# A change to a kernel

A Trainium2 kernel in Tile for eight cores. Each change is traced through the code before it is run; then its result is given, and at the end why.

## The reference

~~~python
import jax, jax.numpy as jnp
from jax import lax
import numpy as np
D_MODEL = 1024
BATCH = 1
SEQ = 1024
DEPTH = 1
CHUNK = 64
Q_BLOCK = 128
HEAD_DIM = 64
FOX_HEADS = 8
SB_HEADS = 8
FOX_WIDTH = FOX_HEADS * HEAD_DIM
SB_WIDTH = SB_HEADS * HEAD_DIM
MIX_WIDTH = FOX_WIDTH + SB_WIDTH
IN_SPLITS = (FOX_WIDTH, FOX_WIDTH, FOX_WIDTH, FOX_WIDTH, FOX_HEADS,
             SB_WIDTH, SB_WIDTH, SB_WIDTH, SB_WIDTH)
IN_WIDTH = 4 * FOX_WIDTH + FOX_HEADS + 4 * SB_WIDTH
DEEPNORM_ALPHA = (2.0 * DEPTH) ** 0.25
DEEPNORM_BETA = (8.0 * DEPTH) ** -0.25
LN_EPS = 1e-5
kernel_name = "hybrid_fox_stickbreaking_deepnorm_adaln"
def _layer_norm(x, gain=None, bias=None):
    xf = x.astype(jnp.float32)
    mu = jnp.mean(xf, axis=-1, keepdims=True)
    var = jnp.mean(jnp.square(xf - mu), axis=-1, keepdims=True)
    y = (xf - mu) * lax.rsqrt(var + LN_EPS)
    if gain is not None:
        y = y * gain.astype(jnp.float32) + bias.astype(jnp.float32)
    return y
def _split_columns(h):
    outs, off = [], 0
    for w in IN_SPLITS:
        outs.append(h[..., off:off + w])
        off += w
    return outs
def _to_heads(t, n_heads):
    b, s, _ = t.shape
    return t.reshape(b, s, n_heads, HEAD_DIM).transpose(0, 2, 1, 3)
def _from_heads(t):
    b, h, s, d = t.shape
    return t.transpose(0, 2, 1, 3).reshape(b, s, h * d)
def _fox_block(q, k, v, f_q, f_k, q_pos, k_pos):
    scale = HEAD_DIM ** -0.5
    s = jnp.einsum('bhqd,bhkd->bhqk', q, k).astype(jnp.float32) * scale
    s = s + (f_q[..., :, None] - f_k[..., None, :])
    causal = k_pos[None, :] <= q_pos[:, None]
    s = jnp.where(causal, s, -jnp.inf)
    p = jax.nn.softmax(s, axis=-1)
    return jnp.einsum('bhqk,bhkd->bhqd', p.astype(v.dtype), v)
def _stick_breaking_block(q, k, v, q_pos, k_pos):
    scale = HEAD_DIM ** -0.5
    z = jnp.einsum('bhqd,bhkd->bhqk', q, k).astype(jnp.float32) * scale
    strict = k_pos[None, :] < q_pos[:, None]
    log_beta = jax.nn.log_sigmoid(z)
    log_keep = jnp.where(strict, jax.nn.log_sigmoid(-z), 0.0)
    later = lax.cumsum(log_keep, axis=3, reverse=True) - log_keep
    w = jnp.where(strict, jnp.exp(log_beta + later), 0.0)
    return jnp.einsum('bhqk,bhkd->bhqd', w.astype(v.dtype), v)
def setup_float32(seed: int = 0) -> dict:
    key = jax.random.key(0)
    ks = jax.random.split(key, 16)
    x = jax.random.normal(ks[0], (BATCH, SEQ, D_MODEL), jnp.float32)
    c = jax.random.normal(ks[1], (BATCH, D_MODEL), jnp.float32)
    w_ada = jax.random.normal(ks[2], (DEPTH, D_MODEL, 3 * D_MODEL), jnp.float32) * (0.5 * D_MODEL ** -0.5)
    b_ada = 0.02 * jax.random.normal(ks[3], (DEPTH, 3 * D_MODEL), jnp.float32)
    col_scale = []
    for idx, w in enumerate(IN_SPLITS):
        is_value = idx in (2, 6)
        col_scale.append(jnp.full((w,), DEEPNORM_BETA if is_value else 1.0, jnp.float32))
    col_scale = jnp.concatenate(col_scale)
    w_in = jax.random.normal(ks[4], (DEPTH, D_MODEL, IN_WIDTH), jnp.float32) * (D_MODEL ** -0.5) * col_scale
    b_f = 2.0 + 0.5 * jax.random.normal(ks[5], (DEPTH, FOX_HEADS), jnp.float32)
    w_out = jax.random.normal(ks[6], (DEPTH, MIX_WIDTH, D_MODEL), jnp.float32) * (MIX_WIDTH ** -0.5) * DEEPNORM_BETA
    ln_g = 1.0 + 0.02 * jax.random.normal(ks[7], (DEPTH, D_MODEL), jnp.float32)
    ln_b = 0.02 * jax.random.normal(ks[8], (DEPTH, D_MODEL), jnp.float32)
    return {"x": x, "c": c, "w_ada": w_ada, "b_ada": b_ada, "w_in": w_in, "b_f": b_f,
            "w_out": w_out, "ln_g": ln_g, "ln_b": ln_b}
def reference_float32(x, c, w_ada, b_ada, w_in, b_f, w_out, ln_g, ln_b):
    dtype = x.dtype
    seq = x.shape[1]
    n_blocks = seq // Q_BLOCK
    pos = jnp.arange(seq, dtype=jnp.int32)
    for layer in range(DEPTH):
        mod = jax.nn.silu(c) @ w_ada[layer] + b_ada[layer]
        shift = mod[:, :D_MODEL]
        scale = mod[:, D_MODEL:2 * D_MODEL]
        gate = mod[:, 2 * D_MODEL:]
        u = (_layer_norm(x) * (1.0 + scale[:, None, :].astype(jnp.float32))
             + shift[:, None, :].astype(jnp.float32)).astype(dtype)
        h = u @ w_in[layer]
        fq, fk, fv, fg, ff, sq, sk, sv, sg = _split_columns(h)
        log_f = jax.nn.log_sigmoid(ff.astype(jnp.float32) + b_f[layer].astype(jnp.float32))
        f_cum = jnp.cumsum(log_f, axis=1).transpose(0, 2, 1)
        fq, fk, fv = _to_heads(fq, FOX_HEADS), _to_heads(fk, FOX_HEADS), _to_heads(fv, FOX_HEADS)
        sq, sk, sv = _to_heads(sq, SB_HEADS), _to_heads(sk, SB_HEADS), _to_heads(sv, SB_HEADS)
        fox_out, sb_out = [], []
        for i in range(n_blocks):
            qs, ke = i * Q_BLOCK, (i + 1) * Q_BLOCK
            q_pos, k_pos = pos[qs:ke], pos[:ke]
            fox_out.append(_fox_block(fq[:, :, qs:ke], fk[:, :, :ke], fv[:, :, :ke],
                                      f_cum[:, :, qs:ke], f_cum[:, :, :ke], q_pos, k_pos))
            sb_out.append(_stick_breaking_block(sq[:, :, qs:ke], sk[:, :, :ke], sv[:, :, :ke],
                                                q_pos, k_pos))
        y_fox = _from_heads(jnp.concatenate(fox_out, axis=2)) * jax.nn.silu(fg)
        y_sb = _from_heads(jnp.concatenate(sb_out, axis=2)) * jax.nn.silu(sg)
        y = jnp.concatenate([y_fox, y_sb], axis=-1) @ w_out[layer]
        resid = DEEPNORM_ALPHA * x.astype(jnp.float32) + gate[:, None, :].astype(jnp.float32) * y.astype(jnp.float32)
        x = _layer_norm(resid, ln_g[layer], ln_b[layer]).astype(dtype)
    return x
_drawn_inputs = setup_float32
def setup_float32(seed=0):
    import zlib
    import numpy as np
    out = dict(_drawn_inputs(seed))
    spreads = {}
    factors = {'b_ada': 8.0, 'b_f': 64.0, 'ln_g': 8.19, 'ln_b': 8.56}
    for name, (base, spread) in spreads.items():
        noise = np.random.default_rng([zlib.crc32(name.encode()), seed]).standard_normal(out[name].shape)
        drawn = base * np.exp(spread * noise) if base else spread * noise
        out[name] = __import__('jax').numpy.asarray(drawn.astype(out[name].dtype))
    for name, factor in factors.items():
        out[name] = (out[name] * factor).astype(out[name].dtype)
    return out
def setup_inputs():
    return {k: jnp.asarray(v).astype(jnp.bfloat16) for k, v in setup_float32(0).items()}
def reference(**inputs):
    out = reference_float32(**{k: v.astype(jnp.float32) for k, v in inputs.items()})
    return jax.tree.map(lambda v: v.astype(jnp.bfloat16), out)
~~~

## The kernel

This version passes the check below.

~~~python
import contextlib
from concourse import mybir
import concourse.bass as bass
from concourse import dve_ops
from concourse.libnrt import PhysicalAddress, get_dma_mask_from_physical, logical_to_physical_core_id
F32 = mybir.dt.float32
BF = mybir.dt.bfloat16
AF = mybir.ActivationFunctionType
ALU = mybir.AluOpType
ALPHA = 2.0 ** 0.25
EPS = 1e-5
NEG = -1e30
GROUPS = [list(range(8))]
PIECES = [(0, 512), (512, 768), (768, 1024)]
def input_shard_spec():
    cores = ("core_a", "core_b", "hbm")
    return {"c": (None, cores), "w_ada": (None, cores, None), "x": (None, cores, None)}
def kernel(tc, ins, outs):
    nc = tc.nc
    ET = mybir.EngineType
    with contextlib.ExitStack() as es:
        sb = es.enter_context(tc.sbuf_pool(name="sb", bufs=1))
        pa = es.enter_context(tc.psum_pool(name="pa", bufs=2))
        pb = es.enter_context(tc.psum_pool(name="pb", bufs=3))
        pc = es.enter_context(tc.psum_pool(name="pc", bufs=1))
        es.enter_context(tc.manual_schedule(engines={ET.PE, ET.Activation, ET.DVE, ET.SP, ET.Pool}))
        _body(tc, nc, ins, outs[0], sb, pa, pb, pc, es)
def _body(tc, nc, ins, out, sb, pa, pb, pc, es):
    x, c, w_ada, b_ada = ins["x"], ins["c"], ins["w_ada"], ins["b_ada"]
    w_in, b_f, w_out = ins["w_in"], ins["b_f"], ins["w_out"]
    ln_g, ln_b = ins["ln_g"], ins["ln_b"]
    V, A, G, PE, SP = nc.vector, nc.scalar, nc.gpsimd, nc.tensor, nc.sync
    def T(shape, dt, name):
        return sb.tile(shape, dt, name=name)
    def PA(name, dt=F32):
        return pa.tile([128, 2, 512], dt, name=name, tag="A")
    def PB(name, dt=F32):
        return pb.tile([128, 512], dt, name=name, tag="B")
    def PC(name, dt=F32):
        return pc.tile([128, 512], dt, name=name, tag="C")
    def after(ins_, on):
        tc.add_manual_dep(ins_.ins, on.ins.name,
                          mybir.DependencyInfo(mybir.DependencyClass.Sync, mybir.DependencyReason.DATA), reason="queue order")
    def mm(out_, lhsT, rhs, start, stop=True, skip=False, **kw):
        return PE.matmul(out_, lhsT=lhsT, rhs=rhs, start=start, stop=stop, skip_group_check=skip, **kw)
    ccol = T([128, 1], BF, "ccol")
    A.dma_start(out=ccol[:], in_=c[0:1, :].rearrange("o p -> p o"))
    xm = T([128, 1024], BF, "xm")
    for i in range(2):
        SP.dma_start(out=xm[:, i * 512:(i + 1) * 512], in_=x[0, :, i * 512:(i + 1) * 512])
    wa = T([128, 3072], BF, "wa")
    A.dma_start(out=wa[:, 1024:2048], in_=w_ada[0, :, 1024:2048])
    bada = T([24, 128], BF, "bada")
    A.dma_start(out=bada[:], in_=b_ada[0].rearrange("(t p) -> t p", p=128))
    W = T([128, 8, 513], BF, "W")
    goff = {0: (0, 2056), 1: (512, 2568), 2: (1536, 3592), 3: (1024, 3080)}
    def loadw(g, eng, id_):
        return [eng.dma_start(
            out=W[:, :, g * 128 + s * 64: g * 128 + (s + 1) * 64],
            in_=w_in[0, :, bass.ds(id_ * 64 + goff[g][s], 64)].rearrange("(t p) c -> p t c", p=128)) for s in range(2)]
    pid = SP.partition_id()
    loadw(3, SP, pid)
    SP.dma_start(out=W[:, :, 512:513], in_=w_in[0, :, bass.ds(pid + 2048, 1)].rearrange("(t p) c -> p t c", p=128))
    loadw(0, SP, pid)
    pieces = []
    for i, (a0, a1) in enumerate(PIECES):
        R = (a1 - a0) // 8
        nt = 128 // R
        pieces.append(dict(i=i, a0=a0, a1=a1, w=a1 - a0, h=a0 // 512, nj=a1 // 128, R=R, nt=nt, cw=1024 // nt,
                           Y=T([128, a1 - a0], BF, f"Y{i}"), ya=T([128, 8, R], BF, f"ya{i}"),
                           gat=T([128, 8, 1024 // nt], BF, f"gat{i}")))
    allcol = T([128, 8, 8], F32, "allcol")
    allsh = T([128, 8, 8], F32, "allsh")
    xd = nc.dram_tensor("xd", [8, 128, 1024], BF)
    allgate = T([128, 8, 8], F32, "allgate")
    uT = [T([128, 8, 2, 128], BF, f"uT{h}") for h in range(4)]
    gat2 = T([128, 8, 256], BF, "gatx")
    gat3 = T([128, 8, 512], BF, "gaty")
    gat4 = T([128, 8, 256], BF, "gatz")
    bufs = [allcol, allgate] + uT + [p["ya"] for p in pieces] + [p["gat"] for p in pieces] + [gat2, gat3, gat4, allsh, xd]
    SH, XD = len(bufs) - 2, len(bufs) - 1
    idb = T([128, 128], BF, "idb")
    G.memset(idb[:], 0.0)
    G.affine_select(idb[:], idb[:], pattern=[[-1, 128]], compare_op=ALU.not_equal, fill=1.0, base=0, channel_multiplier=1)
    mh = T([128, 1], F32, "mh")
    G.memset(mh[:], -0.5)
    cx = es.enter_context(tc.collective(replica_groups=GROUPS, shared_outs=[b_[:] for b_ in bufs], sems=len(bufs) + 1))
    def exchange(k, src, **pat):
        n_ = cx.remote_dma_broadcast_einops(bufs[k][:] if not 2 <= k < 6 else bufs[k][:].rearrange("p r t s -> p r (t s)"),
                                            src, remote_sem=cx.sems[k], **pat)
        return lambda: cx.wait_inc(cx.sems[k], n_, acquire=[bufs[k][:]])
    wrm = T([128, 512], BF, "wrm")
    V.memset(wrm[:], 0.0)
    qa = T([128, 1024], BF, "qa")
    ka = T([128, 1024], BF, "ka")
    qf = T([128, 1024], BF, "qf")
    kf = T([128, 1024], BF, "kf")
    qs = T([128, 1024], BF, "qs")
    ks = T([128, 1024], BF, "ks")
    VV = T([128, 8, 128], BF, "VV")
    for t_ in (ks[0:64, :], qf[64:128, :], kf[64:128, :]):
        V.memset(t_, 0.0)
    def warm(n, name):
        d_ = PA(name)[:, 0, :]
        for _ in range(n):
            mm(d_, wrm[:, 0:128], wrm[:], True)
    th = T([128, 1], F32, "th")
    cs = T([128, 1], BF, "cs")
    A.activation(th[:], ccol[:], AF.Tanh, scale=0.5)
    ones64 = T([128, 64], BF, "ones64")
    G.memset(ones64[:], 1.0)
    selS = T([128, 8, 32], BF, "selS")
    G.memset(selS[:], 1.0)
    G.affine_select(selS[:], selS[:], pattern=[[1, 8], [-1, 32]], compare_op=ALU.is_gt, fill=0.0, base=0, channel_multiplier=0)
    ML = T([128, 8, 128], BF, "ML")
    NL = T([128, 8, 128], BF, "NL")
    ctri = T([128, 128], F32, "ctri")
    onesf = T([128, 128], F32, "onesf")
    idf = T([128, 128], F32, "idf")
    selN = T([128, 128], BF, "selN")
    for t_, v_ in ((ML, 0.0), (NL, 0.0)):
        G.memset(t_[:].rearrange("p a b -> p (a b)").bitcast(F32), v_)
    for t_, v_ in ((ctri, 1.0), (onesf, 1.0), (idf, 0.0)):
        G.memset(t_[:], v_)
    G.memset(selN[64:96, :], 0.0)
    G.memset(selN[96:128, :], 1.0)
    st = T([128, 2, 6], F32, "st")
    mv = T([128, 2], F32, "mv")
    for i in range(2):
        V.bn_stats(st[:, i, :], xm[:, i * 512:(i + 1) * 512])
    V.scalar_tensor_tensor(cs[:], th[:], 1.0, ccol[:], op0=ALU.add, op1=ALU.mult)
    V.bn_aggr(mv[:], st[:].rearrange("p a b -> p (a b)"))
    ve1 = T([128, 1], F32, "ve1")
    rs1 = T([128, 1], F32, "rs1")
    V.tensor_scalar(ve1[:], mv[:, 1:2], EPS, None, op0=ALU.add)
    G.tensor_tensor(rs1[:], ve1[:], mh[:], op=ALU.pow)
    pm = PC("pm")
    for j in range(8, 16):
        mm(pm[:, j:j + 1], wa[:, j * 128:(j + 1) * 128], cs[:], j == 8, skip=True)
    warm(2, "warmt")
    nmr = T([128, 1], F32, "nmr")
    xn = T([128, 1024], BF, "xn")
    xnT = [T([128, 256], BF, f"xnT{h}") for h in range(4)]
    V.scalar_tensor_tensor(nmr[:], mv[:, 0:1], -1.0, rs1[:], op0=ALU.mult, op1=ALU.mult)
    A.activation(xn[:, 512:1024], xm[:, 512:1024], AF.Identity, bias=nmr[:, 0:1], scale=rs1[:, 0:1])
    V.tensor_scalar(xn[:, 0:256], xm[:, 0:256], mv[:, 0:1], rs1[:, 0:1], op0=ALU.subtract, op1=ALU.mult)
    colS, colH, colG = (T([128, 8], F32, f"col{k}") for k in range(3))
    colop = V.tensor_scalar(colS[:], pm[:, 8:16], 0.5, None, op0=ALU.mult)
    V.tensor_scalar(xn[:, 256:512], xm[:, 256:512], mv[:, 0:1], rs1[:, 0:1], op0=ALU.subtract, op1=ALU.mult)
    rcv_col = exchange(0, colS[:], repeat="R p f -> S p R f")
    rcv_u = []
    for h in range(4):
        tp = PB(f"tp{h}", BF)
        for t in range(2):
            PE.transpose(tp[:, t * 128:(t + 1) * 128], xn[:, (h * 2 + t) * 128:(h * 2 + t + 1) * 128], idb[:])
        ev = V.tensor_copy(xnT[h][:], tp[:, 0:256])
        rcv_u.append(exchange(2 + h, xnT[h][:], repeat="R p f -> S p R f"))
        if h == 0:
            after(SP.dma_start(out=wa[:, 0:1024], in_=w_ada[0, :, 0:1024]), ev)
    tpc = PC("tpc", BF)
    PE.transpose(tpc[:, 0:24], bada[:], idb[0:24, 0:24])
    bT = T([128, 24], F32, "bT")
    V.tensor_copy(bT[:], tpc[:, 0:24])
    def xrows():
        xf = xd.rearrange("r p c -> (r p) c")
        for p in pieces:
            R, cw = p["R"], p["cw"]
            for e in range(p["nt"]):
                SP.dma_start(out=p["xr"][e * R:(e + 1) * R, :], in_=xf[bass.ds(pid * R + p["a0"], R), e * cw:(e + 1) * cw])
    rcv_col()
    for r_ in rcv_u:
        r_()
    msum = T([128, 16], F32, "msum")
    V.tensor_reduce(msum[:, 8:16], allcol[:].rearrange("p r j -> p j r"), axis=mybir.AxisListType.X, op=ALU.add)
    sc1 = T([128, 8], F32, "sc1")
    V.scalar_tensor_tensor(sc1[:], msum[:, 8:16], 1.0, bT[:, 8:16], op0=ALU.add, op1=ALU.add)
    shT = T([128, 8], BF, "shT")
    Wm = T([128, 8, 513], BF, "Wm")
    def scalew(lo, hi, ts=range(8)):
        return [V.tensor_scalar(Wm[:, t, lo:hi], W[:, t, lo:hi], sc1[:, t:t + 1], None, op0=ALU.mult) for t in ts]
    bias = T([128, 3], F32, "bias")
    def biasof(gk):
        bp = PC(f"bp{gk}")
        for t in range(8):
            mm(bp[:, 0:1], W[:, t, gk * 128:(gk + 1) * 128], shT[:, t:t + 1], t == 0, t == 7)
        V.tensor_copy(bias[:, gk:gk + 1], bp[:, 0:1])
    warm(5, "warm1")
    scalew(384, 513)
    scq = scalew(0, 128)
    for ins_ in loadw(1, SP, pid):
        after(ins_, scq[4])
    bfc = T([128, 1], BF, "bfc")
    SP.dma_start(out=bfc[:], in_=b_f[0:1, bass.ds(pid, 1)].to_broadcast([128, 1]))
    marks = {}
    wo = T([128, 8, 1024], BF, "wo")
    lng, lnb = {}, {}
    for p in pieces:
        i, R, nt, cw = p["i"], p["R"], p["nt"], p["cw"]
        p["xr"] = T([128, cw], BF, f"xr{i}")
        if R not in lng:
            lng[R] = T([128, cw], BF, f"lng{R}")
            lnb[R] = T([128, cw], BF, f"lnb{R}")
    wv = w_out[0].rearrange("(s r d) c -> s d r c", s=2, d=64)
    def late():
        after(SP.dma_start(out=wa[:, 2048:3072], in_=w_ada[0, :, 2048:3072]), marks["colH"])
        loadw(2, SP, pid)
        SP.dma_start(out=wo[0:64, :, :], in_=wv[0])
    def later():
        after(SP.dma_start(out=wo[64:128, :, :], in_=wv[1]), marks["colG"])
        for R in lng:
            nt, cw = 128 // R, 1024 * R // 128
            for e in range(nt):
                SP.dma_start(out=lng[R][e * R:(e + 1) * R, :], in_=ln_g[0:1, e * cw:(e + 1) * cw].to_broadcast([R, cw]))
                SP.dma_start(out=lnb[R][e * R:(e + 1) * R, :], in_=ln_b[0:1, e * cw:(e + 1) * cw].to_broadcast([R, cw]))
    def shift():
        V.tensor_reduce(msum[:, 0:8], allsh[:].rearrange("p r j -> p j r"), axis=mybir.AxisListType.X, op=ALU.add)
        V.tensor_tensor(shT[:], msum[:, 0:8], bT[:, 0:8], op=ALU.add)
    vb = T([128, 129], F32, "vb")
    qs8 = T([128, 1], F32, "qs8")
    def biases():
        bp = PC("bp")
        for t in range(8):
            mm(bp[:, 0:129], shT[:, t:t + 1].to_broadcast([128, 128]), W[:, t, 384:513], t == 0, skip=True)
        for t in range(8):
            mm(bp[:, 132:133], W[:, t, 0:128], shT[:, t:t + 1], False, skip=True)
        V.tensor_copy(vb[:], bp[:, 0:129])
        V.tensor_copy(bias[:, 0:1], bp[:, 132:133])
        V.tensor_scalar(qs8[:], bias[:, 0:1], 0.125, None, op0=ALU.mult)
    mF = T([128, 128], BF, "mF")
    mS = T([128, 128], BF, "mS")
    idn = T([128, 128], BF, "idn")
    hA = T([128, 128], BF, "hA")
    hB = T([128, 128], BF, "hB")
    ntri = T([128, 128], BF, "ntri")
    pairM = {R: T([128, 128], F32, f"pairM{R}") for R in lng}
    pairN = {R: T([128, 128], F32, f"pairN{R}") for R in lng}
    epc = {R: T([128, 1], F32, f"epc{R}") for R in lng}
    V.memset(qs[0:64, :], 0.0)
    for R, m_ in epc.items():
        V.memset(m_[:], EPS / (ALPHA * ALPHA) * 1024 * R / 128)
    zer = T([128, 8], F32, "zer")
    V.memset(zer[:], 0.0)
    nlx = T([128, 8], F32, "nlx")
    V.memset(nlx[:, 0:1], 0.0)
    V.memset(ML[:, :, 98:101], -1.0)
    V.memset(NL[:, :, 96:98], 1.0)
    for t_, v_ in [(idn, 0.0), (hA, 0.0), (hB, 0.0), (mF, 0.0), (mS, 0.0), (ntri, -1.0)] + [(m_, 0.0) for m_ in pairM.values()]:
        V.memset(t_[:], v_)
    ks8 = ks[0:32, :].rearrange("p (b k) -> p b k", b=8)
    G.affine_select(ks8, ks8, pattern=[[-1, 8], [0, 128]], compare_op=ALU.not_equal, fill=-1.0, base=0, channel_multiplier=1)
    G.affine_select(ctri[:], ctri[:], pattern=[[1, 128]], compare_op=ALU.is_ge, fill=0.0, base=0, channel_multiplier=-1)
    G.affine_select(idn[:], idn[:], pattern=[[-1, 128]], compare_op=ALU.not_equal, fill=-1.0, base=0, channel_multiplier=1)
    G.affine_select(selN[96:128, :], selN[96:128, :], pattern=[[0, 128]], compare_op=ALU.is_ge, fill=0.0, base=-2, channel_multiplier=1)
    G.affine_select(selN[96:128, :], selN[96:128, :], pattern=[[0, 128]], compare_op=ALU.is_ge, fill=0.0, base=4, channel_multiplier=-1)
    tpre = T([128, 1], F32, "tpre")
    A.activation(tpre[:], mh[:], AF.Softplus)
    BIG, SM, HU = 1e25, 1e-10, 1e12
    pm2 = PC("pm2")
    def shiftcol():
        for j in range(8):
            mm(pm2[:, j:j + 1], wa[:, j * 128:(j + 1) * 128], cs[:], j == 0, skip=True)
        marks["colH"] = V.tensor_scalar(colH[:], pm2[:, 0:8], 0.5, None, op0=ALU.mult)
        return exchange(SH, colH[:], repeat="R p f -> S p R f")
    def put(t_, base, cm, fill, op=ALU.not_equal, step=1):
        G.affine_select(t_, t_, pattern=[[step, 128]], compare_op=op, fill=fill, base=base, channel_multiplier=cm)
    put(hA[0:64, :], 0, -2, BIG)
    put(hA[0:64, :], -1, -2, 1.0)
    put(hB[0:64, :], 1, 2, -HU, ALU.is_ge, -1)
    put(hB[0:64, :], -1, -2, -SM)
    put(hA[64:128, :], 0, -2, 1.0)
    put(hA[64:128, :], -1, -2, BIG)
    put(hB[64:128, :], -1, -2, -HU, ALU.is_ge, 1)
    put(hB[64:128, :], -1, -2, -SM)
    vp = [PB(f"vp{b}") for b in range(3)]
    def vmm(ts):
        for sti in range(8):
            b, i = divmod(sti, 3)
            for t in ts:
                mm(vp[b][:, i * 129:(i + 1) * 129], uT[t // 2][:, sti, t % 2, :], Wm[:, t, 384:513], t == 0 and i == 0, skip=True)
    QK0 = PA("qk0")
    def qk0(ts):
        for t in ts:
            for h in range(2):
                mm(QK0[:, h, :], Wm[:, t, 0:128], uT[t // 2][:, 4 * h:4 * h + 4, t % 2, :], t == 0, t == 7)
    def scaleact(lo, hi, ts):
        for t in ts:
            A.activation(Wm[:, t, lo:hi], W[:, t, lo:hi], AF.Identity, scale=sc1[:, t:t + 1])
    negb = T([128, 1], F32, "negb")
    for tq in range(4):
        vmm(range(2 * tq, 2 * tq + 2))
        if tq == 2:
            shiftcol()()
            late()
        qk0(range(2 * tq, 2 * tq + 2))
    scalew(128, 256, range(4))
    scaleact(128, 256, range(4, 8))
    shift()
    biases()
    V.scalar_tensor_tensor(negb[:], bfc[:], -1.0, vb[:, 128:129], op0=ALU.mult, op1=ALU.subtract)
    nlf = T([128, 8], F32, "nlf")
    for b in range(3):
        n = 3 if b < 2 else 2
        v3 = vp[b][:, 0:n * 129].rearrange("p (a b) -> p a b", b=129)
        A.activation(nlf[:, b * 3:b * 3 + n], v3[:, :, 128], AF.Softplus, bias=negb[:], scale=-1.0)
    def vadd(b):
        n = 3 if b < 2 else 2
        v3 = vp[b][:, 0:n * 129].rearrange("p (a b) -> p a b", b=129)
        V.tensor_tensor(VV[:, b * 3:b * 3 + n, :], v3[:, :, 0:128],
                        vb[:, 0:128].rearrange("p (o c) -> p o c", o=1).to_broadcast([128, n, 128]), op=ALU.add)
    V.tensor_tensor_scan(nlx[:, 1:8], nlf[:, 0:7], zer[:, 0:7], 0.0, op0=ALU.add, op1=ALU.add)
    vadd(0)
    vadd(1)
    vadd(2)
    k0 = PA("k0")
    kt = {0: k0[:, 0, :]}
    def kmm(h, ts):
        if h not in kt:
            kt[h] = PC("k1")[:]
        for t in ts:
            mm(kt[h], Wm[:, t, 128:256], uT[t // 2][:, 4 * h:4 * h + 4, t % 2, :], t == 0, t == 7)
    G.affine_select(mF[:], mF[:], pattern=[[1, 128]], compare_op=ALU.is_ge, fill=NEG, base=0, channel_multiplier=-1)
    G.affine_select(mS[:], mS[:], pattern=[[1, 128]], compare_op=ALU.is_gt, fill=NEG, base=0, channel_multiplier=-1)
    G.affine_select(ntri[:], ntri[:], pattern=[[-1, 128]], compare_op=ALU.is_ge, fill=0.0, base=0, channel_multiplier=1)
    G.affine_select(idf[:], idf[:], pattern=[[-1, 128]], compare_op=ALU.not_equal, fill=1.0, base=0, channel_multiplier=1)
    idr = T([128, 128], mybir.dt.float32r, "idr")
    G.tensor_copy(idr[:], idf[:])
    def nfrow(h):
        np_ = PB(f"nr{h}")
        for b in range(4):
            mm(np_[:, b * 128:(b + 1) * 128], NL[:, 4 * h + b, :], idb[:], True)
        (A.copy if h == 0 else V.tensor_copy)(kf[96:101, h * 512:(h + 1) * 512], np_[96:101, :])
    nfb = T([128, 1024], F32, "nfb")
    def nfbc(h):
        nbp = PB(f"nbp{h}")
        mm(nbp[:], selN[64:128, :], kf[64:128, h * 512:(h + 1) * 512], True)
        A.copy(nfb[:, h * 512:(h + 1) * 512], nbp[:])
    kmm(0, range(8))
    A.activation(qa[:, 512:1024], QK0[:, 1, :], AF.Identity, bias=qs8[:, 0:1], scale=0.125)
    A.activation(qa[:, 0:512], QK0[:, 0, :], AF.Identity, bias=qs8[:, 0:1], scale=0.125)
    ms = k0[:, 1, :]
    for gk in (1, 2):
        for t in range(8):
            mm(ms[:, gk - 1:gk], W[:, t, gk * 128:(gk + 1) * 128], shT[:, t:t + 1], gk == 1 and t == 0, skip=True)
    for j in range(8):
        mm(ms[:, 2 + j:3 + j], wa[:, (16 + j) * 128:(17 + j) * 128], cs[:], False, skip=True)
    marks["colG"] = V.tensor_scalar(colG[:], ms[:, 2:10], 0.5, None, op0=ALU.mult)
    V.tensor_copy(bias[:, 1:3], ms[:, 0:2])
    A.activation(ka[:, 0:512], kt[0], AF.Identity, bias=bias[:, 1:2])
    rcv_gate = exchange(1, colG[:], repeat="R p f -> S p R f")
    later()
    G.tensor_copy(qf[0:64, :], qa[0:64, :])
    G.tensor_copy(qs[64:128, :], qa[64:128, :])
    nfp = PB("nfp")[:, 0:8]
    mm(nfp, ctri[:], nlf[:], True, False)
    mm(nfp, onesf[:], nlx[:], False, True)
    r1 = T([128, 8], F32, "nr1")
    r2 = T([128, 8], F32, "nr2")
    V.tensor_copy(NL[:, :, 98], nfp)
    V.tensor_tensor(r1[:], nfp, NL[:, :, 98], op=ALU.subtract)
    V.tensor_copy(NL[:, :, 99], r1[:])
    V.tensor_tensor(r2[:], r1[:], NL[:, :, 99], op=ALU.subtract)
    V.tensor_copy(NL[:, :, 100], r2[:])
    kmm(1, range(0, 4))
    scalew(256, 384, range(4))
    nfrow(0)
    nfrow(1)
    kmm(1, range(4, 8))
    V.tensor_scalar(ka[:, 512:1024], kt[1], bias[:, 1:2], None, op0=ALU.add)
    gsum = T([128, 8], F32, "gsum")
    gT = T([128, 8], BF, "gT")
    gall = T([128, 1024], BF, "gall")
    wg = T([128, 8, 4, 258], BF, "wg")
    wsum = T([128, 8], F32, "wsum")
    def gatev():
        rcv_gate()
        V.tensor_reduce(gsum[:], allgate[:].rearrange("p r j -> p j r"), axis=mybir.AxisListType.X, op=ALU.add)
        V.tensor_tensor(gsum[:], gsum[:], bT[:, 16:24], op=ALU.add)
        V.tensor_scalar(gT[:], gsum[:], 0.5 / ALPHA, None, op0=ALU.mult)
    def gateall():
        gtp = PA("gtp")
        for r in range(8):
            mm(gtp[:, r // 4, (r % 4) * 128:(r % 4 + 1) * 128], gT[:, r:r + 1].to_broadcast([128, 128]), idb[:], True)
        A.copy(gall[:], gtp[:].rearrange("p a b -> p (a b)"))
        for t_ in [p["gat"] for p in pieces] + [gat2, gat3, gat4]:
            G.memset(t_[:].rearrange("p r c -> p (r c)").bitcast(F32), 0.0)
        for R, m_ in pairM.items():
            nt = 128 // R
            for k in range(-(nt - 1), nt):
                G.affine_select(m_[:], m_[:], pattern=[[-1, 128]], compare_op=ALU.not_equal, fill=1.0 / 1024, base=k * R, channel_multiplier=1)
            G.tensor_scalar(pairN[R][:], m_[:], -1.0, None, op0=ALU.mult)
    def wgv(rs_):
        for r in rs_:
            V.custom_op(dve_ops.TENSOR_TENSOR_REDUCE, out=wg[:, r, :, 0:256], in0=wo[:, r, :].rearrange("p (e c) -> p e c", e=4),
                        in1=gall[:].rearrange("p (e c) -> p e c", e=4), s0=0.0, s1=1.0, accum_out=wsum[:, r:r + 1])
    def wgp(r):
        G.tensor_tensor(wg[:, r, :, 0:256], wo[:, r, :].rearrange("p (e c) -> p e c", e=4),
                        gall[:].rearrange("p (e c) -> p e c", e=4), op=ALU.mult)
    def wga(r):
        wj = T([128, 4, 256], BF, f"wj{r}")
        A.activation(wj[:], wg[:, r, :, 0:256], AF.Identity, accum_out=wsum[:, r:r + 1])
    def wgm():
        V.tensor_scalar(wg[:, :, :, 256], wsum[:].rearrange("p (r o) -> p r o", o=1).to_broadcast([128, 8, 4]), -1.0 / 1024, None, op0=ALU.mult)
    def xsums(*ps):
        for p in ps:
            p["xs"] = T([128, 1], F32, f"xs{p['i']}")
            xj = T([128, p["cw"]], BF, f"xj{p['i']}")
            A.activation(xj[:], p["xr"][:], AF.Identity, accum_out=p["xs"][:])
    gb = [T([128, 512], F32, f"gb{h}") for h in range(2)]
    gs = [T([128, 512], F32, f"gs{h}") for h in range(2)]
    gp = {}
    def gmm(h, ts):
        if ts[0] == 0:
            gp[h] = PC(f"gp{h}")
        for t in ts:
            mm(gp[h][:], Wm[:, t, 256:384], uT[t // 2][:, 4 * h:4 * h + 4, t % 2, :], t == 0, t == 7)
        if ts[-1] == 7:
            if h == 0:
                A.activation(gb[h][:], gp[h][:], AF.Identity, bias=bias[:, 2:3])
            else:
                V.tensor_scalar(gb[h][:], gp[h][:], bias[:, 2:3], None, op0=ALU.add)
    L = {}
    mcol = T([128, 8, 2], F32, "mcol")
    junk = [T([128, 512], BF, f"junk{i}") for i in range(2)]
    def first(*two):
        zt = PA(f"z1_{two[0][2]}_{two[0][3]}")
        act = []
        for n_, (i, kc, h, j) in enumerate(two):
            n1 = min(512, (i + 1) * 128 - kc * 512)
            q0, q1 = max(j * 128, h * 512), (h + 1) * 512
            n2 = q1 - q0
            sp = PB(f"s1_{i}_{kc}")
            zp = zt[:, n_, :]
            mm(sp[:, 0:n1], qa[0:64, i * 128:(i + 1) * 128], ka[0:64, kc * 512:kc * 512 + n1], True)
            mm(zp[:, 0:n2], ka[64:128, j * 128:(j + 1) * 128], qa[64:128, q0:q1], True)
            if kc * 512 + n1 == (i + 1) * 128:
                mm(sp[:, n1 - 128:n1], hA[0:64, :], hB[0:64, :], False, skip=True)
            if q0 == j * 128:
                mm(zp[:, 0:128], hA[64:128, :], hB[64:128, :], False, skip=True)
            s0 = -3.0e38 if kc == 0 else mcol[:, i, 0:1]
            V.custom_op(dve_ops.TENSOR_TENSOR_REDUCE_ADD_MAX, out=junk[kc][:, 0:n1], in0=sp[:, 0:n1], in1=nfb[:, kc * 512:kc * 512 + n1],
                        s0=s0, s1=1.0, accum_out=mcol[:, i, kc:kc + 1])
            act.append((h, j, n2, zp))
        for h, j, n2, zp in act:
            L[(h, j)] = T([128, n2], BF, f"L_{h}_{j}")
            A.activation(L[(h, j)][:], zp[:, 0:n2], AF.Softplus)
    def msplit(h):
        m = mcol[:, 4 * h:4 * h + 4, h]
        r1_ = T([128, 4], F32, f"r1_{h}")
        mlv = ML[:, 4 * h:4 * h + 4, :]
        V.tensor_copy(mlv[:, :, 96], m)
        V.tensor_tensor(r1_[:], m, mlv[:, :, 96], op=ALU.subtract)
        V.tensor_copy(mlv[:, :, 97], r1_[:])
    def mrow(h, eng=A.copy):
        mp = PB(f"mp{h}")
        for b in range(4):
            mm(mp[:, b * 128:(b + 1) * 128], ML[:, 4 * h + b, :], idn[:], True)
        eng(qf[96:101, h * 512:(h + 1) * 512], mp[96:101, :])
    def suffix(h, eng=A.copy):
        sp = PB(f"suf{h}")
        js = list(range(0 if h == 0 else 1, 4 * h + 4))
        started = set()
        for j in js:
            lo = max(j * 128 - h * 512, 0)
            for e in range(2):
                l2 = max(lo, e * 256)
                if l2 < (e + 1) * 256:
                    mm(sp[e * 64:e * 64 + 32, l2 - e * 256:256], selS[:, j, :], L[(h, j)][:, l2 - lo:(e + 1) * 256 - lo],
                       e not in started, skip=True, tile_position=(0, e * 64))
                    started.add(e)
        for e in range(2):
            eng(qs[0:8, h * 512 + e * 256:h * 512 + (e + 1) * 256], sp[e * 64:e * 64 + 8, 0:256])
    p0 = [(0, 0, 0, 3), (1, 0, 0, 2), (2, 0, 0, 1), (3, 0, 0, 0)]
    p1 = [(4, 0, 1, 0), (4, 1, 1, 7), (5, 0, 1, 1), (5, 1, 1, 6), (6, 0, 1, 2), (6, 1, 1, 5), (7, 0, 1, 3), (7, 1, 1, 4)]
    nfbc(0)
    first(p0[0], p0[1])
    nfbc(1)
    scalew(256, 384, range(4, 8))
    gatev()
    G.tensor_copy(kf[0:64, :], ka[0:64, :])
    G.tensor_copy(ks[64:128, :], ka[64:128, :])
    exchange(XD, xm[:], repeat="R p f -> S R p f")()
    xrows()
    gmm(0, range(0, 4))
    first(p0[2], p0[3])
    msplit(0)
    gmm(0, range(4, 8))
    first(p1[0], p1[1])
    gateall()
    first(p1[2], p1[3])
    wgv(range(0, 1))
    suffix(0)
    first(p1[4], p1[5])
    mrow(0)
    gmm(1, range(0, 4))
    first(p1[6], p1[7])
    msplit(1)
    def scores(p, j):
        i, h = p["i"], p["h"]
        q0, q1 = max(j * 128, p["a0"]), p["a1"]
        n = q1 - q0
        diag = q0 == j * 128
        if j == 0:
            p["ofs"] = PB(f"ofs{i}")
            p["shared"] = p is pieces[1]
            p["rs"] = p["ofs"][:, 256:512] if p["shared"] else PB(f"rs{i}")[:, :]
        sp = PA(f"se_{i}_{j}")
        lo = q0 - max(j * 128, h * 512)
        mm(sp[:, 0, 0:n], kf[:, j * 128:(j + 1) * 128], qf[:, q0:q1], True)
        mm(sp[:, 1, 0:n], ks[:, j * 128:(j + 1) * 128], qs[:, q0:q1], True)
        mm(sp[:, 1, 0:n], ntri[:], L[(h, j)][:, lo:lo + n], False, skip=True)
        if diag and p is pieces[-1]:
            mm(sp[:, 0, 0:128], idb[:], mF[:], False, skip=True)
            mm(sp[:, 1, 0:128], idb[:], mS[:], False, skip=True)
        Pw = T([128, 2, n], BF, f"Pw_{i}_{j}")
        A.activation(Pw[:], sp[:, :, 0:n], AF.Exp)
        if diag and p is not pieces[-1]:
            G.affine_select(Pw[:, :, 0:128], Pw[:, :, 0:128], pattern=[[-1, 2], [1, 128]], compare_op=ALU.is_ge, fill=0.0,
                            base=0, channel_multiplier=-1)
        p[j] = Pw
    def pv(p, j, part):
        Pw = p[j]
        lo, wd = max(j * 128, p["a0"]) - p["a0"], p["w"]
        ofs, rs = p["ofs"], p["rs"]
        if part == 0:
            for b in range(lo // 128, wd // 128):
                mm(rs[:, b:b + 1], Pw[:, 0, b * 128 - lo:(b + 1) * 128 - lo], ones64[:, 0:1], not p.get("rsopen"), skip=True)
                p["rsopen"] = True
            return
        st_ = j == 0 and not p["shared"]
        mm(ofs[0:64, lo:wd], VV[:, j, 0:64], Pw[:, 0, :], st_, skip=True)
        mm(ofs[64:128, lo:wd], VV[:, j, 64:128], Pw[:, 1, :], st_, skip=True)
    def fin1(p):
        i, nb = p["i"], p["w"] // 128
        rc = p["rc"] = T([128, nb], mybir.dt.float32r if p is pieces[-1] else F32, f"rc{i}")
        hl = p["rhl"] = T([128, 2, nb], BF, f"rhl{i}")
        with nc.allow_low_precision(reason="the second part carries the rest"):
            V.reciprocal(rc[:], p["rs"][:, 0:nb])
            if p is pieces[-1]:
                return
            V.reciprocal(hl[:, 0, :], p["rs"][:, 0:nb])
        V.tensor_tensor(hl[:, 1, :], rc[:], hl[:, 0, :], op=ALU.subtract)
    def fin2(p):
        i, wd, h = p["i"], p["w"], p["h"]
        rb = p["rs"]
        for b in range(wd // 128):
            ob = rb[0:64, b * 128:(b + 1) * 128]
            if p is pieces[-1]:
                mm(ob, p["rc"][:, b:b + 1].to_broadcast([128, 64]), idr[:], True)
                continue
            for z in range(2):
                mm(ob, p["rhl"][:, z, b:b + 1].to_broadcast([128, 64]), idb[:], z == 0, z == 1)
        if p["shared"]:
            return
        fin3(p)
    def fin3(p):
        i, wd, h, rb = p["i"], p["w"], p["h"], p["rs"]
        go = p["a0"] - h * 512
        gg = gs[h]
        if p is pieces[-1]:
            V.tensor_tensor(p["Y"][:], p["ofs"][:, 0:wd], gg[:, go:go + wd], op=ALU.mult)
            p["last"] = V.tensor_tensor(p["Y"][0:64, :], rb[0:64, 0:wd], p["Y"][0:64, :], op=ALU.mult)
        else:
            V.tensor_tensor(gg[0:64, go:go + wd], rb[0:64, 0:wd], gg[0:64, go:go + wd], op=ALU.mult)
            V.tensor_tensor(p["Y"][:], p["ofs"][:, 0:wd], gg[:, go:go + wd], op=ALU.mult)
        exchange(6 + i, p["Y"][:].rearrange("p (s f) -> p s f", s=8), rearrange="R P S F -> S P R F")()
    def outproj(p, mid=None):
        i, R, nt, cw = p["i"], p["R"], p["nt"], p["cw"]
        op = p["op"] = PB(f"op{i}") if p is pieces[-1] else PC(f"op{i}")
        pl = pieces[-1]
        vt = p["vt"] = pl["rs"][:, 500:503] if p is pieces[0] else PA(f"vt{i}")[:, 0, 0:3]
        tiles = [(slice(e * R, (e + 1) * R), dict(skip=True, tile_position=(0, e * R))) for e in range(nt)]
        wide = cw == 512
        mn = p["mn"] = vt[:, 1:2] if wide else op[:, 256:257]
        for rows, kw in tiles:
            mm(op[rows, 0:cw], idb[:, rows], p["xr"][:], True, **kw)
        def small():
            fresh = p is not pieces[0] or not pl.get("rsopen")
            if p is pieces[0]:
                pl["rsopen"] = True
            for rows, kw in tiles:
                mm(vt[rows, 0:1], pairM[R][:, rows], epc[R][:], fresh, **kw)
                mm(mn[rows, 0:1], pairN[R][:, rows], p["xs"][:], False, **kw)
        if not wide:
            small()
        for n_, r in enumerate((0, 1, 2, 3, 4, 5, 7, 6)):
            if n_ == 4 and mid is not None:
                mid()
            for e, (rows, kw) in enumerate(tiles):
                if wide:
                    mm(op[rows, 0:512], p["ya"][:, r, :], wg[:, r, 2 * e:2 * e + 2, 0:256], False, **kw)
                else:
                    mm(op[rows, 0:257], p["ya"][:, r, :], wg[:, r, e, 0:257], False, **kw)
        p["small"] = small
    def outmean(p):
        R, nt, mn = p["R"], p["nt"], p["mn"]
        p["small"]()
        if p is pieces[0]:
            for r in range(8):
                for e in range(nt):
                    mm(mn[e * R:(e + 1) * R, :], p["ya"][:, r, :], wg[:, r, 0, 256:257], False, skip=True, tile_position=(0, e * R))
    def ln2a(p):
        ln2n(p)
        ln2q(p)
    def ln2n(p):
        i = p["i"]
        nm = p["nm"] = T([128, 1], F32, f"nm{i}")
        (V.tensor_copy if p is pieces[0] else A.copy)(nm[:], p["mn"])
    def ln2q(p):
        i, cw, op, nm = p["i"], p["cw"], p["op"], p["nm"]
        sq = T([128, cw], F32, f"sq{i}")
        s2 = p["s2"] = T([128, 1], F32, f"sxx{i}")
        A.activation(sq[:], op[:, 0:cw], AF.Square, bias=nm[:, 0:1], accum_out=s2[:])
    def ln2t(p):
        t1 = p["t1"] = T([128, p["cw"]], F32, f"t1{p['i']}")
        V.scalar_tensor_tensor(t1[:], p["op"][:, 0:p["cw"]], p["nm"][:, 0:1], lng[p["R"]][:], op0=ALU.add, op1=ALU.mult)
    def ln2v(p):
        R = p["R"]
        for e in range(p["nt"]):
            rows = slice(e * R, (e + 1) * R)
            mm(p["vt"][rows, 0:1], pairM[R][:, rows], p["s2"][:], False, skip=True, tile_position=(0, e * R))
    def ln2r(p):
        i, vt = p["i"], p["vt"]
        rs2 = p["rs2"] = T([128, 1], F32, f"rs2{i}")
        va = T([128, 1], F32, f"va{i}")
        if p is pieces[0]:
            V.tensor_copy(va[:], vt[:, 0:1])
            G.tensor_tensor(rs2[:], va[:], mh[:], op=ALU.pow)
        else:
            A.activation(va[:], vt[:, 0:1], AF.Sqrt)
            V.reciprocal(rs2[:], va[:])
    def ln2b(p):
        i, R, cw = p["i"], p["R"], p["cw"]
        res = p["res"] = T([128, cw], BF, f"res{i}")
        V.scalar_tensor_tensor(res[:], p["t1"][:], p["rs2"][:, 0:1], lnb[R][:], op0=ALU.mult, op1=ALU.add)
    def own(p):
        for k_, t_, rows, _ in p["parts"]:
            V.tensor_copy(bufs[k_][rows, 0, :], p["res"][rows, :])
    def store(p, dep=None):
        R, nt = p["R"], p["nt"]
        ov = out[0, p["a0"]:p["a1"], :].rearrange("(r w) (e c) -> e w r c", r=8, e=nt)
        for e in range(nt):
            src = p["parts"][-1][1] if e >= nt // 2 else p["gat"]
            d_ = SP.dma_start(out=ov[e], in_=src[e * R:(e + 1) * R, :, :])
            if dep is not None:
                after(d_, dep)
    def stores():
        with tc.If(pid == 0):
            store(pieces[0], pieces[-1]["last"])
            store(pieces[1])
            store(pieces[2])
    def gather(p, when=0):
        parts = [x_ for x_ in p["parts"] if x_[3] == when]
        kept, res = p is not pieces[0], p["res"]
        for arm in tc.SwitchCoreId([mybir.EngineType.Pool], n=128):
            rank = arm.logical % 8
            phys = [logical_to_physical_core_id(arm.logical - rank + r, arm.node_id_4, trn_type="TRN2") for r in range(8)]
            mine = bin(get_dma_mask_from_physical(arm.pa.phys, phys[0])).count("1")
            for k_, t_, rows, _ in parts if rank or not kept else []:
                cx.remote_dma(bufs[k_][rows, rank, :], res[rows, :], remote_sem=cx.sems[k_], local_sem=cx.sems[len(bufs)],
                              pid=PhysicalAddress.from_phys(phys[0]).pnc, routing_id=arm.pa.rid,
                              dma_engine_mask=get_dma_mask_from_physical(arm.pa.phys, phys[0]))
            if rank == 0:
                n_ = sum(bin(get_dma_mask_from_physical(q, phys[0])).count("1") for q in phys[kept:])
                for k_, t_, rows, _ in parts:
                    cx.wait_inc(cx.sems[k_], n_, acquire=[bufs[k_][:]])
            if p is pieces[-1]:
                cx.wait_inc(cx.sems[len(bufs)], mine * sum(len(q["parts"]) for q in (pieces if rank else pieces[:1])), block_collective=True)
    def tanhs(h):
        tg = T([128, 512], F32, f"tg{h}")
        A.activation(tg[:], gb[h][:], AF.Tanh, scale=0.5)
        V.scalar_tensor_tensor(gs[h][:], tg[:], 1.0, gb[h][:], op0=ALU.add, op1=ALU.mult)
    lo_, hi_ = slice(0, 64), slice(64, 128)
    pA, pB, pC = pieces
    pA["parts"] = [(9, pA["gat"], lo_, 0), (13, gat3, hi_, 0)]
    pB["parts"] = [(10, pB["gat"], lo_, 0), (14, gat4, hi_, 0)]
    pC["parts"] = [(11, pC["gat"], lo_, 0), (12, gat2, hi_, 0)]
    units = [(p, j) for p in pieces for j in range(p["nj"])]
    todo, pre = {}, {}
    def at(idx, f, *a_):
        todo.setdefault(idx, []).append((f, a_))
    at(0, gmm, 1, range(4, 8))
    at(0, wgv, range(1, 2))
    at(1, mrow, 1, V.tensor_copy)
    at(1, suffix, 1, V.tensor_copy)
    at(2, tanhs, 0)
    at(2, wgv, range(2, 3))
    at(3, wgp, 7)
    at(5, wgv, range(3, 4))
    at(8, wgv, range(4, 5))
    at(9, wgv, range(5, 6))
    at(11, wga, 7)
    at(12, xsums, pA)
    at(12, wgv, range(6, 7))
    at(12, wgm)
    at(12, tanhs, 1)
    at(12, xsums, pB, pC)
    idx = 0
    while idx < len(units) + 2 or any(k >= idx for k in todo):
        if idx < len(units):
            scores(*units[idx])
        if idx % 2 == 1:
            us = [u for u in (idx - 3, idx - 2) if 0 <= u < len(units)]
            for f, a_ in pre.pop(idx, []):
                f(*a_)
            for u in us:
                pv(*units[u], 0)
                if units[u][1] == units[u][0]["nj"] - 1 and not units[u][0]["shared"]:
                    fin1(units[u][0])
            for u in us:
                if 0 <= u < len(units):
                    p, j = units[u]
                    pv(p, j, 1)
                    if j == p["nj"] - 1:
                        if p["shared"]:
                            fin1(p)
                        tail = p is pieces[-1]
                        if not p["shared"]:
                            at(idx if tail else idx + 2, fin2, p)
                        if tail:
                            sqw = T([128, 1], F32, "sqw")
                            A.activation(sqw[:], mh[:], AF.Sqrt, scale=-1.0)
                            at(idx, outproj, pB)
                            at(idx, ln2a, pB)
                            at(idx, ln2t, pB)
                            at(idx, outproj, pC, lambda: ln2v(pB))
                            at(idx, ln2r, pB)
                            at(idx, ln2a, pC)
                            at(idx, ln2b, pB)
                            at(idx, ln2t, pC)
                            at(idx, ln2v, pC)
                            at(idx, ln2r, pC)
                            at(idx, own, pB)
                            at(idx, gather, pB)
                            at(idx, ln2b, pC)
                            at(idx, own, pC)
                            at(idx, gather, pC)
                            at(idx, stores)
                        elif p is pieces[0]:
                            at(idx + 7, outproj, p, lambda: fin2(pieces[1]))
                            at(idx + 7, outmean, p)
                            at(idx + 7, ln2n, p)
                            at(idx + 7, fin3, pieces[1])
                            at(idx + 8, ln2q, p)
                            pre[idx + 10] = [(ln2v, (p,))]
                            at(idx + 10, ln2r, p)
                            at(idx + 10, ln2t, p)
                            at(idx + 10, ln2b, p)
                            at(idx + 10, gather, p)
        for f, a_ in todo.pop(idx, []):
            f(*a_)
        idx += 1
~~~

## The check

Each version is built for the chip and then run in the instruction-level simulator with its race detector on. The run must end, and the outputs must be finite and agree with the reference within bounds. A version can fail by a data race, a semaphore race, a deadlock, NaN or inf, wrong values, a read of memory that it has not written, or a refusal by the build. The simulator fills memory that was never written with NaN and refuses most reads of bytes that still belong to an earlier tile. Tile gives a tile its slot at its first write; tiles of one tag take their slots in the order in which the code first writes them, while other ready work may be reordered; a deadlock over slots is found when the kernel is built.

## Change 1, to the kernel above

~~~diff
--- before.py
+++ after.py
@@ -694,14 +694,15 @@
     at(12, wgm)
     at(12, tanhs, 1)
     at(12, xsums, pB, pC)
+    batches = {3: (0, 1), 5: (2, 3), 8: (4, 5, 6), 11: (7, 8, 9), 14: (10, 11, 12), 17: (13, 14, 15), 19: (16, 17)}
     idx = 0
     while idx < len(units) + 2 or any(k >= idx for k in todo):
         if idx < len(units):
             scores(*units[idx])
-        if idx % 2 == 1:
-            us = [u for u in (idx - 3, idx - 2) if 0 <= u < len(units)]
-            for f, a_ in pre.pop(idx, []):
-                f(*a_)
+        for f, a_ in pre.pop(idx, []):
+            f(*a_)
+        if idx in batches:
+            us = batches[idx]
             for u in us:
                 pv(*units[u], 0)
                 if units[u][1] == units[u][0]["nj"] - 1 and not units[u][0]["shared"]:
~~~

### Trace

1. Hunks, in order.
 - New dict `batches = {3: (0, 1), 5: (2, 3), 8: (4, 5, 6), 11: (7, 8, 9), 14: (10, 11, 12), 17: (13, 14, 15), 19: (16, 17)}`, which replaces the odd-index pairs.
 - `pre.pop(idx, [])` now runs at every `idx`, ahead of the batch test.
 - `us = batches[idx]` feeds `pv` and `fin1`, touching `rs`/`ofs` (tag B) and the `Pw` tiles. No new tile, semaphore or shape.

2. Coverage. The pieces give `nj` = 4, 6, 8, so there are 18 units: A is 0–3, B is 4–9, C is 10–17. The batches list 0 to 17 once each, in ascending order. The loop ends at `len(units) + 2` = 20, so `idx` 19 runs. No product is lost or doubled.

3. Is every `p[j]` made before `pv` reads it? `scores(*units[idx])` runs first at each trip. Batch 3 needs unit 1, batch 8 needs unit 6, batch 14 needs unit 12, and batch 19 needs unit 17, which was made at 17. The newest unit in each batch is two trips old. `p["ofs"]` and `p["rs"]` are bound at j = 0: trip 0, trip 4, trip 10. All are bound before trips 3, 8 and 14.

4. Does a `Pw` live longer than its slot? Unit 4 now waits until trip 8 rather than 7, and unit 7 until 11 rather than 9. Each is `T([128, 2, n], BF, f"Pw_{i}_{j}")`, a distinct name, so a distinct tag in pool `sb`. No later tile takes its bytes, and SBUF use is unchanged.

5. Events hung on the trip number. Unit 3 still falls in trip 5: `fin1(pA)` runs there, `fin2(pA)` is put at 7, `outproj(pA)` at 12, `ln2q` at 13, and `pre[15]` holds `ln2v`. Unit 9 still falls in trip 11, where the shared branch calls `fin1(pB)`; `fin2(pB)` comes as `mid` at 12 and finds `rhl`. Unit 17 remains in trip 19 with the whole tail.
 Trip 15 is not in `batches`; would `ln2v` be dropped? The pop now stands outside the batch test, so `ln2v(pA)` runs at 15 before `todo[15]` runs `ln2r`. This closes.

6. Tag B holds three slots. First-write order, by the code: `mp1` and `suf1` at trip 1, `rs0` at 3 (part 0), then `ofs0`, then `ofs1` at 8, `rs2` at 12 through `vt`, `ofs2` at 14, `op2` at 19. The former order was the same, with `ofs1` at 7 and `ofs2` at 13.
 Can this cycle? `ofs1` needs the slot left by trip-1 tiles, whose readers `mrow`/`suffix` copy at trip 1. `rs2` and `ofs2` need the slots of `rs0` and `ofs0`, last read in `fin3(pA)` at trip 7. `op2` needs that of `ofs1`, last read by `fin3(pB)` at 12. Each release is issued earlier than its taker on every queue involved, and none waits on a later `pv`.

7. Accumulation flags for B. In batch 8 part 0 runs for units 4, 5 and 6 before any part 1. Unit 4's first matmul has start true, with M = 128, so all four quadrants of the bank lose their bits, as the Trainium skill's PSUM page states for `first_mm`. Later `rs` columns and `ofs` columns 0:256 use start false: overwrite first, then add. Running three units' part 0 first changes no column's set of terms.

8. Accumulation flags for C, which share a bank with A's `vt` at columns 500:503. At trip 12 `small()` finds `rsopen` unset, so `fresh` is true; two tiles of 64 rows clear quadrants 0–1 and 2–3, and `rsopen` becomes true.
 Could C's `pv` now come before it? C's first batch is 14, later than before. Its column 0 and 1 writes have start false and find clear bits, so they overwrite. `ln2v(pA)` at 15 adds to column 500, whose bit is set by `small()`, and C's products at 14 have no start that would clear it. `fin2(pC)`, which does start, is at 19, after `ln2r(pA)` read `vt` at 15.

9. At trip 7 `fin2(pA)`/`fin3(pA)` now precede units 4 and 5. `fin2` writes `rs0` after `fin1` at 5 read it, and units 4–6 write the other bank `ofs1`. `gs[0]` comes from `tanhs(0)` at trip 2. The exchange on semaphore 6 keeps its order against those of 7 and 8.

10. PE writes and DVE/ACT reads of one bank: `ln2n` reads `mn` in the `rs2` bank at 12, with `pv` writes at 14. These are ordinary tile accesses, ordered by the dependencies generated between engines; no manual semaphore is involved. The Pool queue (diagonal `affine_select`, `gather`) keeps its former order, as nothing moved there.

11. Weighing: the riskiest spot is the C bank shared with `vt`; `if p is pieces[0]: pl["rsopen"] = True` at trip 12, ahead of batch 14, closes it. The `pre` call at 15 survives because its pop was moved out. No fault is found, and the forecast is a pass.

Verdict before the run: it passes the check (chance of passing: 94 in 100).

### Result

The version passed the check.

## Why change 1 passed

A near version gave wrong values:

~~~text
AssertionError: relative error 2.657201e+02 > 2e-2
assert 265.7201294591365 < 0.02
~~~

From that version to this one:

~~~diff
--- before.py
+++ after.py
@@ -700,8 +700,8 @@
         if idx < len(units):
             scores(*units[idx])
+        for f, a_ in pre.pop(idx, []):
+            f(*a_)
         if idx in batches:
             us = batches[idx]
-            for f, a_ in pre.pop(idx, []):
-                f(*a_)
             for u in us:
                 pv(*units[u], 0)
~~~

The riskiest thing in regrouping the value products was the callback table. For piece A, unit 3 is still in trip 5, so `pre[idx + 10] = [(ln2v, (p,))]` files `ln2v` under 15. Trip 15 is not a key of `batches`. What keeps the result right is that `for f, a_ in pre.pop(idx, []):` stands outside `if idx in batches:`, so it runs every trip, ahead of `ln2r` in `todo[15]`. The former odd-trip test also reached 15.

The near version had the pop inside the batch test. There `ln2v(pA)` is never issued, and nothing complains about the entry left over in `pre`. Column 0 of `vt` then holds only the `epc` term: two entries of 1/1024 times EPS/ALPHA² · 512, so 1e-5/1.414 = 7.07e-6. `ln2r` raises that to -0.5, giving about 376 in place of the true inverse deviation. Rows 0 to 511 come out finite but far too large, which fits the relative error of 265.7. The message names no line, yet those lines are all that differ.

The deciding rule comes from the code: a callback keyed by trip number runs only if that trip pops its table. The rest of the regrouping leaves every unit covered once and each `Pw` made two trips or more before use.

The trace in hindsight. The forecast was right. Step 5 decided it: it worked out the key 15, saw that 15 is missing from `batches`, and closed the doubt on "The pop now stands outside the batch test", the very placement that the near version lacked. Recounted: units 0 to 17 once each, newest unit two trips old in all seven batches, `ofs1` first written at 8 instead of 7, `ofs2` at 14 instead of 13. Step 11 names the C bank shared with `vt` as the riskiest spot, while the near version fails at the `pre` pop. The slot-order argument of step 6 and the flag arguments of steps 7 and 8 are settled by the pass as far as the simulator goes; no chip run is shown.

To carry over. When a loop's condition changes from a regular pattern to a table of trips, list every callback filed under a computed trip number and check that its trip still reaches the line that pops it.
